# A change to a kernel

A Trainium2 kernel in Tile. Each change is traced through the code before it is run; then its result is given, and at the end why.

## The inputs

From the reference program:

~~~python
D_MODEL = 1024
BATCH = 1
SEQ = 512
DEPTH = 2
POOL_WINDOWS = (2, 4, 8, 16)
POOL_GROUP = 64
POOL_WIDTH = POOL_GROUP * len(POOL_WINDOWS)
ATTN_HEADS = 4
ATTN_HEAD_DIM = 64
ATTN_WIDTH = ATTN_HEADS * ATTN_HEAD_DIM
IDX_HEADS = 8
IDX_DIM = 64
TOPK_MAX = 256
Q_BLOCK = 128
HGRN_HEADS = 4
HGRN_EXPAND = 128
HGRN_HEAD_V = 128
HGRN_KW = HGRN_HEADS * HGRN_EXPAND
HGRN_VW = HGRN_HEADS * HGRN_HEAD_V
HGRN_CHUNK = 64
KEY_MAX = 1.0 - 1e-6
REL_BUCKETS = 32
REL_MAX_DIST = 128
D_FF = 2816
N_SUB = 3
DN_ALPHA = (2 * DEPTH) ** 0.25
DN_BETA = (8 * DEPTH) ** -0.25
LN_EPS = 1e-5
RMS_EPS = 1e-6
MIX_WIDTH = POOL_WIDTH + ATTN_WIDTH + HGRN_VW
MIX_IN_WIDTHS = (POOL_WIDTH, ATTN_WIDTH, ATTN_WIDTH, ATTN_WIDTH, IDX_HEADS * IDX_DIM, IDX_DIM, IDX_HEADS,
                 HGRN_KW, HGRN_KW, HGRN_VW, HGRN_VW, 3 * D_MODEL)
MIX_IN_WIDTH = sum(MIX_IN_WIDTHS)
MIX_SPLITS = tuple(int(s) for s in np.cumsum(MIX_IN_WIDTHS)[:-1])
kernel_name = 'hybrid_pool_dsa_hgrn2_block'
def setup_inputs(seed: int = 0) -> dict:
    key = jax.random.key(seed)
    ks = jax.random.split(key, 16)
    f32 = jnp.float32
    def n(k, shape):
        return jax.random.normal(k, shape, f32)
    x = n(ks[0], (BATCH, SEQ, D_MODEL))
    c = n(ks[1], (BATCH, D_MODEL))
    w_ada = n(ks[2], (DEPTH, D_MODEL, N_SUB * 3 * D_MODEL)) * (0.3 * D_MODEL ** -0.5)
    b_ada = 0.01 * n(ks[3], (DEPTH, N_SUB * 3 * D_MODEL))
    ln_g = 1.0 + 0.02 * n(ks[4], (DEPTH, N_SUB, D_MODEL))
    ln_b = 0.02 * n(ks[5], (DEPTH, N_SUB, D_MODEL))
    ffn_w_in = n(ks[6], (DEPTH, 2, D_MODEL, 2 * D_FF)) * D_MODEL ** -0.5
    ffn_w_out = n(ks[7], (DEPTH, 2, D_FF, D_MODEL)) * (DN_BETA * D_FF ** -0.5)
    mix_w_in = n(ks[8], (DEPTH, D_MODEL, MIX_IN_WIDTH)) * D_MODEL ** -0.5
    pool_w = n(ks[9], (DEPTH, len(POOL_WINDOWS), POOL_GROUP, POOL_GROUP)) * POOL_GROUP ** -0.5
    pool_scale = 1.0 + 0.02 * n(ks[10], (DEPTH, POOL_WIDTH))
    rel_bias = 0.5 * n(ks[11], (REL_BUCKETS, ATTN_HEADS))
    hgrn_lb = 1.0 + 0.1 * n(ks[12], (DEPTH, HGRN_KW))
    hgrn_norm_g = 1.0 + 0.02 * n(ks[13], (DEPTH, HGRN_VW))
    row_scale = jnp.concatenate([jnp.full((POOL_WIDTH,), POOL_WIDTH ** -0.5, f32),
                                 jnp.full((ATTN_WIDTH,), ATTN_WIDTH ** -0.5, f32),
                                 jnp.full((HGRN_VW,), HGRN_VW ** -0.5, f32)])
    w_branch = n(ks[14], (DEPTH, MIX_WIDTH, D_MODEL)) * row_scale[None, :, None]
    w_out = n(ks[15], (DEPTH, D_MODEL, D_MODEL)) * (DN_BETA * D_MODEL ** -0.5)
    return {'x': x, 'c': c, 'w_ada': w_ada, 'b_ada': b_ada, 'ln_g': ln_g, 'ln_b': ln_b,
            'ffn_w_in': ffn_w_in, 'ffn_w_out': ffn_w_out, 'mix_w_in': mix_w_in,
            'pool_w': pool_w, 'pool_scale': pool_scale, 'rel_bias': rel_bias,
            'hgrn_lb': hgrn_lb, 'hgrn_norm_g': hgrn_norm_g, 'w_branch': w_branch, 'w_out': w_out}
def setup_inputs(seed=0):
    import zlib
    import numpy as np
    out = dict(_drawn_inputs(seed))
    spreads = {}
    factors = {'b_ada': 5.652,
     'pool_scale': 8.0,
     'hgrn_lb': 8.0,
     'hgrn_norm_g': 28.593,
     'rel_bias': 3.987}
    for name, (base, spread) in spreads.items():
        noise = np.random.default_rng([zlib.crc32(name.encode()), seed]).standard_normal(out[name].shape)
        drawn = base * np.exp(spread * noise) if base else spread * noise
        out[name] = __import__('jax').numpy.asarray(drawn.astype(out[name].dtype))
    for name, factor in factors.items():
        out[name] = (out[name] * factor).astype(out[name].dtype)
    return out
~~~

## The kernel

This version passes the check below. Parts that the changes do not touch are left out, as marked.

~~~python
import math
from contextlib import ExitStack
import numpy as np
import concourse.bass as bass
import concourse.tile as tile
from concourse import mybir
from concourse._compat import with_exitstack
F32 = mybir.dt.float32
F32R = mybir.dt.float32r
U8 = mybir.dt.uint8
AF = mybir.ActivationFunctionType
ALU = mybir.AluOpType
AX = mybir.AxisListType
P = 128
D = 1024
T = 512
DEPTH = 2
DFF = 2816
KT = D // P
NTOK = T // P
NFF = DFF // P
NH = 4
IH = 8
SLOTS = 75
ALPHA = (2 * DEPTH) ** 0.25
LN_EPS = 1e-5
RMS_EPS = 1e-6
KEY_MAX = 1.0 - 1e-6
IDX_SCALE = (64 ** -0.5) * (8 ** -0.5)
TOPK = 128
HALVES = (slice(0, 64), slice(64, 128))
ADA_EVERY = 17000.0
NEG = -1e30
FAR = -3.0e38
MARK = -3.4e38
BW = 640
C_A, C_Q, C_V, C_QI, C_KI, C_HQ, C_HF, C_HI, C_HG, C_G = 0, 256, 768, 1024, 1536, 1608, 2120, 2632, 3144, 3656
K_ID, K_SUM, K_CM, K_RS, K_RC, K_IW, K_OH = 0, 128, 256, 768, 1280, 1312, 1314
K_MK = K_OH + BW
K_END = K_MK + P + 2 * 256
def shape_constants():
    k = np.zeros((P, K_END), np.float32)
    p = np.arange(P)
    k[:, K_ID:K_ID + P] = np.eye(P)
    k[:, K_SUM:K_SUM + P] = p[:, None] % 32 == p[None, :] % 32
    k[:, K_CM + 384:K_CM + 512] = np.where(p[None, :] <= p[:, None], 0.0, FAR)
    k[:, K_RS:K_RS + T] = (np.arange(T) % 8 != 0)[None, :]
    for g, w in enumerate((2, 4, 8, 16)):
        r = slice(64 * (g % 2), 64 * (g % 2) + 64)
# ... lines 50 to 59 left out
    for n, w in enumerate((8, 16)):
        right = p[(p // w) % 2 == 1]
        lv = (p[:, None] // (2 * w) == right[None, :] // (2 * w)) & ((p[:, None] // w) % 2 == 0)
        m[:, P + 256 * n:P + 256 * (n + 1)] = np.tile(lv, (1, 4))
    return k
class Task:
    def __init__(self, gen, t):
        self.gen, self.t, self.want, self.done = gen, t, None, False
class Pace:
    SLACK = {"V": 2500.0, "S": 2500.0, "G": 4000.0}
    MARGIN = 700.0
    def __init__(self, tc):
        self.tc = tc
        self.clk = {"PE": 0.0, "V": 0.0, "S": 0.0, "G": 0.0}
        self.tasks, self.cur, self.free, self.ticks = [], None, 4, 0
    def cost(self, e, op, n, f32):
        if e == "PE":
            return 147.0 if op == "transpose" else (4.0 * n if f32 else max(n, 256)) / 2.4
        if e == "V":
            return 65.0 + n / (1.92 if op in ("tensor_scalar", "tensor_copy") else 0.96)
        if e == "S":
            return 190.0 + n / 1.4
        return 90.0 + n * (1.0 if op == "tensor_scalar" else 2.2)
    def op(self, e, name, aps, f32, ins):
        n = max(math.prod(a.shape[1:]) for a in aps)
        t0 = self.cur.t if self.cur else self.clk["PE"]
        end = max(self.clk[e], t0) + self.cost(e, name, n, f32)
        self.clk[e] = end
        if self.cur:
            self.cur.t = end + 100.0
            if e == "PE":
                self.tc.keep_in_program_order(ins)
    def spawn(self, gen, delay=0.0):
        task = Task(gen, self.clk["PE"] + delay)
        self.tasks.append(task)
        return task
    def ready(self, task):
        if task.want == "PE":
            return self.clk["PE"] >= task.t + self.MARGIN
        if task.want == "bank":
            return self.free > 0
        if task.want is None:
            return True
        if task.want == "tick":
            return self.ticks > task.seen
        if callable(task.want):
            return task.want()
        return self.clk[task.want] <= self.clk["PE"] + self.SLACK[task.want]
    def step(self, task):
        self.cur = task
        try:
            task.want, task.seen = next(task.gen), self.ticks
        except StopIteration:
            task.done = True
            self.tasks.remove(task)
        self.cur = None
    def tick(self):
        if self.cur is None:
            self.ticks += 1
            for task in list(self.tasks):
                while not task.done and self.ready(task):
                    self.step(task)
    def join(self, *tasks):
        while not all(t.done for t in tasks):
            self.tick()
            if not all(t.done for t in tasks):
                self.clk["PE"] += 200.0
class Paced:
    def __init__(self, pace, eng, name):
        self.pace, self.eng, self.name = pace, eng, name
    def __getattr__(self, op):
        f = getattr(self.eng, op)
        def call(*a, **k):
            ins = f(*a, **k)
            if op != "dma_start":
                out = [k["out"] if "out" in k else a[0]]
                if self.name != "PE":
                    out += [v for v in (*a, *k.values()) if hasattr(v, "shape")]
                self.pace.op(self.name, op, out, self.name == "PE" and a[1].dtype == F32, ins)
            return ins
        return call
# ... lines 141 to 162 left out
):
    nc = tc.nc
    pace = Pace(tc)
    V, S, G, PE = (Paced(pace, e, n) for e, n in ((nc.vector, "V"), (nc.scalar, "S"), (nc.gpsimd, "G"), (nc.tensor, "PE")))
    cp = ctx.enter_context(tc.tile_pool(name="cp", bufs=1))
    wp = ctx.enter_context(tc.tile_pool(name="wp", bufs=SLOTS))
    rp = ctx.enter_context(tc.tile_pool(name="rp", bufs=2))
    hp = ctx.enter_context(tc.tile_pool(name="hp", bufs=3))
    sp = ctx.enter_context(tc.tile_pool(name="sp", bufs=8))
    mp = ctx.enter_context(tc.tile_pool(name="mp", bufs=2))
    pm = ctx.enter_context(tc.tile_pool(name="pm", bufs=4, space=bass.MemoryType.PSUM))
    pq = ctx.enter_context(tc.tile_pool(name="pq", bufs=4, space=bass.MemoryType.PSUM))
    dp = ctx.enter_context(tc.tile_pool(name="dp", bufs=1, space=bass.MemoryType.DRAM))
    def slot(name, dt=F32):
        return wp.tile([P, T], dt, name=name, tag="w")
    def bank(name):
        return pm.tile([P, 512], F32, name=name, tag="mm")
    def sbank(name):
        return pq.tile([P, 512], F32, name=name, tag="sm")
    def claim(name):
        while pace.free == 0:
            yield "bank"
        pace.free -= 1
        return sbank(name)
    def drop():
        pace.free += 1
    def small(w, name):
        return sp.tile([P, w], F32, name=name, tag="s%d" % w)
    kc = cp.tile([P, K_OH], F32, name="kc")
# ... lines 192 to 195 left out
    mk = cp.tile([P, P + 512], U8, name="mk")
    mhalf = cp.tile([P, 4], F32, name="mhalf")
    V.memset(mhalf, -0.5)
    ones = cp.tile([P, 1], F32, name="ones")
    V.memset(ones, 1.0)
    def load_masks():
        nc.sync.dma_start(kc[:, K_CM:K_OH], consts[:, K_CM:K_OH])
        for o in (0, 320):
            mf = slot("mf")
            nc.sync.dma_start(mf[:, 0:320], consts[:, K_MK + o:K_MK + o + 320])
            G.tensor_copy(mk[:, o:o + 320], mf[:, 0:320])
    def rows_T(srcs, n, dst):
        r = slot("rows")
        o = 0
        for ap, m in srcs:
            nc.sync.dma_start(r[o:o + m, 0:P], ap)
            o += m
        def turn():
            ps = sbank("ps_rows")
            PE.transpose(ps[:, 0:n], r[0:n, 0:P], ident[0:n, 0:n])
            tc.keep_in_program_order(V.tensor_copy(dst, ps[:, 0:n]))
        return turn
    condT = cp.tile([P, 8], F32, name="condT")
    rows_T([(c.rearrange("o (r p) -> (o r) p", p=P), 8)], 8, condT)()
    S.activation(condT, condT, AF.Silu)
    badaT = cp.tile([P, 144], F32, name="badaT")
    parT = cp.tile([P, 20], F32, name="parT")
    psT, ngT, lbT = parT[:, 0:4], parT[:, 4:12], parT[:, 12:20]
    def early_params():
        turns = [rows_T([(b_ada[l:l + 1].rearrange("l (r p) -> (l r) p", p=P), 72)], 72, badaT[:, 72 * l:72 * l + 72])
                 for l in range(DEPTH)]
        turns.append(rows_T([(pool_scale.rearrange("l (r p) -> (l r) p", p=P), 4),
                (hgrn_norm_g.rearrange("l (r p) -> (l r) p", p=P), 8),
                (hgrn_lb.rearrange("l (r p) -> (l r) p", p=P), 8)], 20, parT))
        return turns
    modT = {}
    def load_raw(src, k, w, name):
        r = rp.tile([P, k, w], F32, name=name, tag="raw")
        nc.sync.dma_start(r, src.rearrange("(k p) c -> p k c", p=P))
        return r
    def ada_chunk(l, j, q, red):
        acc = slot("ada_acc")
        c0 = j * 3072 + q * 512
        raw = []
        def load():
            k = len(raw)
            if k < KT:
                raw.append(slot("ada_raw"))
                tc.keep_in_program_order(nc.sync.dma_start(raw[k], w_ada[l, k * P:k * P + P, c0:c0 + 512]))
        for k in range(3):
            load()
        t = pace.clk["PE"] + 3000.0
        yield lambda: pace.clk["PE"] >= t
        for k in range(KT):
            load()
            yield "V"
            if k == 0:
                V.tensor_scalar(acc, raw[k], condT[:, 0:1], None, op0=ALU.mult)
            else:
                V.scalar_tensor_tensor(acc, raw[k], condT[:, k:k + 1], acc, op0=ALU.mult, op1=ALU.add)
# ... lines 256 to 259 left out
    def ada_sum(l, j, q0, n, red):
        if (l, j) not in modT:
            modT[l, j] = mp.tile([P, 24], F32, name="modT", tag="modT", bufs=4)
        pace.cur.t += 14000.0
        yield "PE"
        ps = yield from claim("ps_ada")
# ... lines 266 to 272 left out
    def gate_bc(l, j):
        g = small(8, "gt")
        V.tensor_scalar(g, modT[l, j][:, 16:24], 0.5, 0.5, op0=ALU.mult, op1=ALU.add)
        yield "PE"
        ps = yield from claim("ps_gt")
        PE.transpose(ps[0:8, 0:P], g, ident)
        row = mp.tile([8, P], F32, name="grow", tag="grow")
        S.activation(row, ps[0:8, 0:P], AF.Copy)
        drop()
        d = dp.tile([1, D], F32, name="gd_%d_%d" % (l, j))
        G.dma_start(d.rearrange("o (r p) -> (o r) p", p=P), row)
        gate_d[l, j] = d
    gate_d, ada_t, ada_at = {}, {}, [0.0]
    def ada(l, j, qs):
        red = mp.tile([P, 64], F32, name="red", tag="red")
        q0 = qs[0]
        for q in qs:
            yield lambda: pace.clk["PE"] >= ada_at[0]
            ada_at[0] = pace.clk["PE"] + ADA_EVERY
            yield from ada_chunk(l, j, q, red[:, (q - q0) * 16:(q - q0) * 16 + 16])
            if q in (3, 5):
                yield from ada_sum(l, j, q0, q + 1 - q0, red)
                q0 = 4
        yield from gate_bc(l, j)
    def bcast(row, name):
        res = []
        for h in range(2):
            b = slot(name)
            nc.sync.dma_start(b, row[:, h * 512:h * 512 + 512].broadcast_to([P, 512]))
            res.append(b)
        return res
    def split(src, shape):
        hi = hp.tile(shape, F32R, name="whi", tag="hi")
        lo = hp.tile(shape, F32R, name="wlo", tag="lo")
        S.activation(hi, src, AF.Copy)
        V.tensor_tensor(lo, src, hi.bitcast(F32), op=ALU.subtract)
        return hi, lo
    def split_slot(src, name):
        hi, lo = slot(name + "h", F32R), slot(name + "l", F32R)
        S.activation(hi, src, AF.Copy)
        V.tensor_tensor(lo, src, hi.bitcast(F32), op=ALU.subtract)
        return hi, lo
    def split_rows(src):
        return tuple(zip(*(split_slot(src[:, i], "wk") for i in range(2))))
    def row(w, i, cs):
        return w[i][:, cs] if isinstance(w, tuple) else w[:, i, cs]
    def mm3(ps, st, mv, first, last):
        (sh, sl), (mh, ml) = st, mv
        PE.matmul(ps, sh, mh, start=first, stop=False)
        PE.matmul(ps, sh, ml, start=False, stop=False)
        PE.matmul(ps, sl, mh, start=False, stop=last)
        pace.tick()
    def proj_T(wt, xs, ps, k0=0, nk=KT, tok=slice(0, T)):
        for k in range(k0, k0 + nk):
            mm3(ps, (wt[0][:, k], wt[1][:, k]), (xs[k][0][:, tok], xs[k][1][:, tok]), k == k0, k == k0 + nk - 1)
    def once(f):
        got = []
        def get():
            if not got:
                got.append(f())
            return got[0]
        return get
    def col_units(Wd, c0, n, fns, w=256, raw=None):
        for o in range(0, n, w):
            r = (lambda: raw) if raw is not None else once(lambda o=o: load_raw(Wd[:, c0 + o:c0 + o + min(w, n - o)], KT, min(w, n - o), "raw"))
            for u in range(0, min(w, n - o), P):
                cw = min(P, n - o - u)
                yield (lambda r=r, u=u, cw=cw: split(r()[:, :, u:u + cw], [P, KT, cw])), fns[(o + u) // P]
    def row_units(pairs, nk, Wd, n, w, consume, tail=4):
        for dh in range(n):
            ps, held = [], []
            for k0 in range(0, nk, 4):
                kn = min(4, nk - k0)
                r = once(lambda k0=k0, kn=kn, dh=dh: load_raw(Wd[k0 * P:(k0 + kn) * P, dh * w:dh * w + w], kn, w, "raw_d"))
                for o in range(0, kn, 2):
                    def mm(wt, kb=k0 + o, dh=dh, ps=ps, held=held):
                        if not ps:
                            ps += [bank("ps_d") for _ in range(NTOK)]
                        held.append((kb, wt))
                        if nk - tail <= kb < nk - 2:
                            return
                        for t in range(NTOK):
                            tt = slice(t * P, t * P + P)
                            for kb_, (hi, lo) in held:
                                for i in range(2):
                                    ah, al = pairs[kb_ + i]
                                    mm3(ps[t][:, 0:w], (ah[:, tt], al[:, tt]), (row(hi, i, slice(0, w)), row(lo, i, slice(0, w))), kb_ + i == 0, kb_ + i == nk - 1)
                            if kb == nk - 2:
                                consume(dh, t, ps[t])
                        held.clear()
                    kept = n > 1 and dh == n - 1 and k0 + o >= nk - tail
                    yield (lambda r=r, o=o, kept=kept: split_rows(r()[:, o:o + 2]) if kept else split(r()[:, o:o + 2], [P, 2, w])), mm
    xt = [[None, None] for _ in range(NTOK)]
    def load_x(q):
        for t in range(NTOK):
            if q % 2 == 0:
                xt[t][q // 2] = slot("x")
            c0 = q % 2 * 256
            tc.keep_in_program_order(nc.sync.dma_start(xt[t][q // 2][:, c0:c0 + 256], x[0, t * P:t * P + P, q * 256:q * 256 + 256]))
    modT[0, 0] = mp.tile([P, 24], F32, name="modT", tag="modT", bufs=4)
    gb0 = cp.tile([P, 8], F32, name="gb0")
    raw0 = {}
    def pairs0(a):
        return a.rearrange("p (n c) -> p n c", n=2)
    def load_first(q):
        for k in range(KT):
            raw0[q, k] = slot("ada0")
            tc.keep_in_program_order(nc.sync.dma_start(pairs0(raw0[q, k]),
                                                       pairs0(w_ada[0, k * P:k * P + P, 0:2 * D])[:, :, 256 * q:256 * q + 256]))
    def ada_first(q):
        pin = tc.keep_in_program_order
        acc = slot("ada_acc")
        def chain():
            for k in range(KT):
                pin(V.tensor_scalar(acc, raw0[q, k], condT[:, k:k + 1], None, op0=ALU.mult) if k == 0 else
                    V.scalar_tensor_tensor(acc, raw0[q, k], condT[:, k:k + 1], acc, op0=ALU.mult, op1=ALU.add))
        def finish():
            ps, mod = sbank("ps_ada"), modT[0, 0]
            for r in range(4):
                pin(PE.matmul(ps[:, r:r + 1], acc[:, r * P:r * P + P], ones, start=True, stop=True))
            pin(V.tensor_tensor(pairs0(mod[:, 0:16])[:, :, 2 * q:2 * q + 2], pairs0(ps[:, 0:4]),
                                pairs0(badaT[:, 0:16])[:, :, 2 * q:2 * q + 2], op=ALU.add))
            pin(V.tensor_scalar(gb0[:, 2 * q:2 * q + 2], mod[:, 8 + 2 * q:10 + 2 * q], 1.0, None, op0=ALU.add))
        return chain, finish
    load_first(0)
    param_turns = early_params()
    lnT = cp.tile([P, 96], F32, name="lnT")
    omlb = cp.tile([P, 8], F32, name="omlb")
    def late_params():
        load_masks()
        rows_T([(ln_g.rearrange("l j (r p) -> (l j r) p", p=P), 48), (ln_b.rearrange("l j (r p) -> (l j r) p", p=P), 48)], 96, lnT)()
        pin = tc.keep_in_program_order
        mx, e, sm = small(4, "lbm"), small(8, "lbe"), small(4, "lbs")
        pin(V.tensor_tensor(mx, lbT[:, 0:4], lbT[:, 4:8], op=ALU.max))
# ... lines 407 to 413 left out
        pin(V.tensor_tensor(sm, e[:, 0:4], e[:, 4:8], op=ALU.add))
        pin(V.tensor_tensor(omlb[:, 4:8], sm, e[:, 0:4], op=ALU.subtract))
        pin(V.tensor_tensor(omlb[:, 0:4], e[:, 0:4], e[:, 0:4], op=ALU.subtract))
        pin(V.tensor_scalar(omlb, omlb, -1.0, 1.0, op0=ALU.mult, op1=ALU.add))
    bias_r = dp.tile([NH, BW], F32, name="bias_r")
    bias_d = dp.tile([NH, P * BW], F32, name="bias_d")
    def make_bias():
# ... lines 421 to 423 left out
        rb = mp.tile([32, NH], F32, name="rb", tag="rb", bufs=1)
        nc.sync.dma_start(rb, rel_bias)
        pace.cur.t += 5000.0
        for n, (o, w) in enumerate(((0, 512), (512, 128))):
# ... lines 428 to 430 left out
            sb = slot("rbo")
            S.activation(sb[0:NH, 0:w], ps[0:NH, 0:w], AF.Copy)
            drop()
            nc.sync.dma_start(bias_r[:, o:o + w], sb[0:NH, 0:w])
        for h in range(NH):
            nc.sync.dma_start(bias_d[h].rearrange("(p f) -> p f", f=BW), bias_r[h:h + 1, :].broadcast_to([P, BW]))
    def prep_scales(l, j):
        gb = small(16, "gb")
        mod = modT[l, j]
        o = (l * 3 + j - 1) * 8
        V.scalar_tensor_tensor(gb[:, 0:8], mod[:, 8:16], 1.0, lnT[:, o:o + 8], op0=ALU.add, op1=ALU.mult)
        V.scalar_tensor_tensor(gb[:, 8:16], mod[:, 8:16], 1.0, lnT[:, 48 + o:56 + o], op0=ALU.add, op1=ALU.mult)
        V.tensor_tensor(gb[:, 8:16], gb[:, 8:16], mod[:, 0:8], op=ALU.add)
        return gb
    def prep_half(gb, xs, half, ks=range(KT)):
        for k2 in ks[::2]:
# ... lines 447 to 453 left out
            for k in (k2, k2 + 1):
                hm = mp.tile([P, 256], F32, name="hm", tag="hm", bufs=4)
                pv = ps[:, (k - k2) * 256:(k - k2) * 256 + 256]
                if k % 2:
                    S.activation(hm, pv, AF.Identity, scale=gb[:, k:k + 1], bias=gb[:, 8 + k:9 + k])
                else:
                    V.tensor_scalar(hm, pv, gb[:, k:k + 1], gb[:, 8 + k:9 + k], op0=ALU.mult, op1=ALU.add)
                hh, ll = (a[:, half * 256:half * 256 + 256] for a in xs[k])
                S.activation(hh, hm, AF.Copy)
                V.tensor_tensor(ll, hm, hh.bitcast(F32), op=ALU.subtract)
            drop()
            pace.cur.t = t0
    nxt = {}
    def begin_next(l, j, half):
        l, j = (l, j + 1) if j < 2 else (l + 1, 0)
        if l == DEPTH:
            return
        if half == 0:
            if (l, j) in ada_t:
                pace.join(ada_t[l, j])
            xs = [(slot("xh", F32R), slot("xl", F32R)) for _ in range(KT)]
            nxt[l, j] = [xs, prep_scales(l, j)]
        xs, gb = nxt[l, j][0:2]
        nxt[l, j].append(pace.spawn(prep_half(gb, xs, half), max(0.0, max(pace.clk["V"], pace.clk["G"]) - pace.clk["PE"])))
    def entry(l, j, xs, units, evict):
        ws, pss = [], []
        def first(wt, i):
            if i == 0:
                xs.extend(nxt[l, j][0])
                pace.join(nxt[l, j][2])
            ws.append(wt)
            pss.append(bank("ps_e"))
            m = wt[0].shape[2]
            proj_T(wt, xs, pss[i][0:m, 0:256], tok=slice(0, 256))
# ... lines 488 to 494 left out
        for i, (sp_, _) in enumerate(units):
            yield sp_, (lambda wt, i=i: first(wt, i))
    def entry0(xs, Wd, raws, evict):
        pin = tc.keep_in_program_order
        rawx = [[slot("rawx").rearrange("p (k c) -> p k c", k=4) for _ in range(2)] for _ in range(2)]
        def load_w(q):
            rows = slice(256 * q, 256 * q + 256)
            for o, r in zip((0, DFF), raws):
                pin(nc.sync.dma_start(r[:, 2 * q:2 * q + 2], Wd[rows, o:o + 256].rearrange("(k p) c -> p k c", p=P)))
            for o, r in zip((256, DFF + 256), rawx):
                pin(nc.sync.dma_start(r[q // 2][:, q % 2 * 2:q % 2 * 2 + 2], Wd[rows, o:o + P].rearrange("(k p) c -> p k c", p=P)))
        load_x(0)
# ... lines 507 to 514 left out
        for n in range(3):
            ws.append([(a[:, 0:4], a[:, 4:8]) for a in (hp.tile([P, KT, P], F32R, name="w" + t, tag=t) for t in ("hi", "lo"))])
        for n in range(3):
            ws.append([[slot("we", F32R).rearrange("p (k c) -> p k c", k=4) for _ in range(2)] for _ in range(2)])
        steps = [ada_first(q) for q in range(4)]
        pxs = {}
        def transposed(k):
            pxs[k] = sbank("ps_x")
            for t in range(NTOK):
                pin(PE.transpose(pxs[k][:, t * P:t * P + P], xt[t][k // 4][:, (k % 4) * P:(k % 4) * P + P], ident))
        def modulated(q):
            for k in (2 * q, 2 * q + 1):
                a = slot("hm")
                pin(S.activation(a, pxs[k], AF.Identity, scale=gb0[:, k:k + 1], bias=modT[0, 0][:, k:k + 1]))
                pin(S.activation(xs[k][0], a, AF.Copy))
                pin(V.tensor_tensor(xs[k][1], a, xs[k][0].bitcast(F32), op=ALU.subtract))
        def weights(q):
            kr = slice(q % 2 * 2, q % 2 * 2 + 2)
            for n, (hi, lo) in enumerate(ws):
                src = raws[n % 2][:, 2 * q:2 * q + 2, n // 2 * P:n // 2 * P + P] if n < 4 else rawx[n % 2][q // 2][:, kr]
                pin(S.activation(hi[q // 2][:, kr], src, AF.Copy))
                pin(V.tensor_tensor(lo[q // 2][:, kr], src, hi[q // 2][:, kr].bitcast(F32), op=ALU.subtract))
        def products(k, ns):
            for n in ns:
                hi, lo = (a[k // 4][:, k % 4] for a in ws[n])
                for i, (a, b) in enumerate(((hi, xs[k][0]), (lo, xs[k][0]), (hi, xs[k][1]))):
                    pin(PE.matmul(pss[n], a, b, start=k == 0 and i == 0, stop=k == KT - 1 and i == 2))
        steps[0][0]()
        for turn in param_turns:
# ... lines 544 to 562 left out
    def affine(l, j):
        gr = bcast(ln_g[l, j:j + 1], "lng")
        br = bcast(ln_b[l, j:j + 1], "lnb")
        for t in range(NTOK):
            for h in range(2):
                G.tensor_tensor(xt[t][h], xt[t][h], gr[h], op=ALU.mult)
                G.tensor_tensor(xt[t][h], xt[t][h], br[h], op=ALU.add)
    def finish(t, mv, rstd, gr, br):
        nb = small(1, "nb")
        V.scalar_tensor_tensor(nb, mv[:, 0:1], -1.0, rstd, op0=ALU.mult, op1=ALU.mult)
        a, b = xt[t]
        S.activation(b, b, AF.Identity, scale=rstd, bias=nb)
        e = V if t == NTOK - 1 else G
        e.tensor_tensor(b, b, gr[1], op=ALU.mult)
        V.scalar_tensor_tensor(a, a, mv[:, 0:1], gr[0], op0=ALU.subtract, op1=ALU.mult)
        V.scalar_tensor_tensor(a, a, rstd, br[0], op0=ALU.mult, op1=ALU.add)
        e.tensor_tensor(b, b, br[1], op=ALU.add)
        for h in range(2):
            nc.sync.dma_start(out[0, t * P:t * P + P, h * 512:h * 512 + 512], xt[t][h])
    def residual_norm(l, j):
        stats, gate, fin = {}, [], []
        final = l == DEPTH - 1 and j == 2
        def consume(dh, t, ps):
            if not gate:
                gate.extend(bcast(gate_d.pop((l, j)), "gate"))
            if t not in stats:
                stats[t] = mp.tile([P, 2, 6], F32, name="stats", tag="stats", bufs=4)
                if final and not fin:
                    fin.extend((bcast(ln_g[l, j:j + 1], "lng"), bcast(ln_b[l, j:j + 1], "lnb")))
            tmp = slot("tmp")
# ... lines 593 to 595 left out
            if dh == 1:
                mv = small(2, "mv")
                V.bn_aggr(out=mv, in_=stats[t])
                rstd = small(1, "rstd")
                G.tensor_scalar(rstd, mv[:, 1:2], LN_EPS, None, op0=ALU.add)
                G.tensor_tensor(rstd, rstd, mhalf[:, 0:1], op=ALU.pow)
                if final:
# ... lines 603 to 609 left out
    def ffn(l, f, background):
# ... lines 611 to 613 left out
        def evict(n, ps):
            if n == 0:
                background()
            if n % 2 == 0:
                gate_ps[n // 2] = ps
                return
            s = slot("s")
            S.activation(s, gate_ps.pop(n // 2), AF.Silu)
            V.tensor_tensor(s, s, ps, op=ALU.mult)
            hT.append(split_slot(s, "h"))
        def run(n):
            def mm(wt):
                ps = bank("ps_f")
                proj_T(wt, xs, ps)
                evict(n, ps)
            return mm
        units = []
        raws = (None, None) if l + j else [rp.tile([P, KT, 256], F32, name="raw", tag="raw") for _ in range(2)]
        for i in (range(0, NFF, 2) if l + j else range(3, NFF, 2)):
            m = min(2, NFF - i)
            g, u = (list(col_units(W1, o + i * P, m * P, [run(2 * (i + a) + b) for a in range(m)])) for b, o in enumerate((0, DFF)))
            units += [v for pair in zip(g, u) for v in pair]
        if l + j:
            yield from entry(l, j, xs, units[0:3], evict)
        else:
            entry0(xs, W1, raws, evict)
        yield from units[3 if l + j else 0:]
        yield from row_units(hT, NFF, W2, 2, 512, residual_norm(l, j), 6)
    def mixer(l):
        xs = []
        W = mix_w_in[l]
        st = {}
        kiT, qiT, qT, kT, iv, hq, ya, yb, yc = [], [], [], [], [], {}, [], [], []
        tasks = {}
        def run(fn):
            def mm(wt):
                ps = bank("ps_m")
                m = wt[0].shape[2]
                proj_T(wt, xs, ps[0:m])
                fn(ps)
            return mm
        def take_ki(ps):
            wi, kh, kl = slot("wi"), slot("kih", F32R), slot("kil", F32R)
            S.activation(wi[64:72], ps[64:72], AF.Copy)
            for r in HALVES:
                S.activation(kh[r], ps[0:64], AF.Copy)
            for r in HALVES:
                V.tensor_tensor(kl[r], ps[0:64], kh[0:64].bitcast(F32), op=ALU.subtract)
            kiT.extend((wi, kh, kl))
            st["wiN"] = mp.tile([P, NTOK, IH], F32, name="wiN", tag="wiN")
        def take_qi(ps):
            for o, r in enumerate(HALVES):
                q = slot("qiT", F32R)
                S.activation(q[r], ps[r], AF.Copy)
                V.tensor_tensor(q[HALVES[1 - o]], ps[r], q[r].bitcast(F32), op=ALU.subtract)
                qiT.append(q)
            if len(qiT) == IH:
                tasks["idx"] = pace.spawn(indexer(st, *kiT, qiT), 600.0)
        def take_qk(n, ps):
            if n < 2:
                for o, r in enumerate(HALVES):
                    q = slot("qT", F32R)
                    S.activation(q[r], ps[r], AF.Copy, scale=0.125)
                    V.scalar_tensor_tensor(q[HALVES[1 - o]], ps[r], 0.125, q[r].bitcast(F32), op0=ALU.mult, op1=ALU.subtract)
                    qT.append(q)
                return
            for r in HALVES:
                kh, kl = slot("kh", F32R), slot("kl", F32R)
                for r2 in HALVES:
                    S.activation(kh[r2], ps[r], AF.Copy)
                for r2 in HALVES:
                    V.tensor_tensor(kl[r2], ps[r], kh[r].bitcast(F32), op=ALU.subtract)
                kT.append((kh, kl))
            if n == 3:
                tasks["att"] = pace.spawn(attention(l, qT, kT, st, tasks["idx"], yb))
        def take_v(dh, t, ps):
            if t == 0:
                st["v"] = [slot("vN"), slot("vN2")]
            S.activation(st["v"][t // 2][:, (t % 2) * 256:(t % 2) * 256 + 256], ps[:, 0:256], AF.Copy)
        def take_i(dh, t, ps):
            v = slot("iv")
            S.activation(v, ps, AF.Copy)
            iv.append(v)
        def take_h(kind, h, ps):
            o = slot("hproj")
            S.activation(o, ps, AF.Sigmoid if kind == "f" else AF.Silu, scale=-1.0 if kind == "f" else 1.0)
            hq[kind, h] = o
            if kind == "f":
                tasks[h] = pace.spawn(hgrn_head(l, h, hq["q", h], o, hq["g", h], iv, yc), 600.0)
        def take_a(g2, ps):
            a = slot("a")
            S.activation(a, ps, AF.Copy)
            tasks["a", g2] = pace.spawn(pool_branch(l, g2, a, ya), 600.0)
        gates = {}
        def take_g(d, b, ps):
            g = slot("gate")
            S.activation(g, ps, AF.Tanh, scale=0.5)
            gates[d, b] = g
        merged, ys = [], []
        def branch(d):
            def mm(wt):
                if not ys:
                    pace.join(*tasks.values())
                    ys.extend(ya + yb + [y for _, y in sorted(yc, key=lambda y: y[0])])
                m = None
                for b, (k0, nk) in enumerate(((0, 2), (2, 2), (4, 4))):
                    ps = bank("ps_br")
                    proj_T(wt, ys, ps, k0=k0, nk=nk)
                    g = gates.pop((d, b))
                    V.scalar_tensor_tensor(g, g, 1.0, ps, op0=ALU.add, op1=ALU.mult)
                    if m is not None:
                        G.tensor_tensor(g, g, m, op=ALU.add)
                    m = g
                merged.append(split_slot(m, "mg"))
            return mm
        def gate_units(i):
            for b in range(3):
                yield from col_units(W, C_G + b * D + i * 256, 256,
                                     [run(lambda ps, d=2 * i + o, b=b: take_g(d, b, ps)) for o in range(2)])
        first = list(col_units(W, C_KI, 72, [None])) + list(col_units(W, C_QI, 512, [run(take_qi)] * 4))
        yield from entry(l, 1, xs, first[0:3], lambda n, ps: take_ki(ps) if n == 0 else take_qi(ps))
        yield from first[3:]
        yield from row_units(xs, KT, W[:, C_HI:C_HI + 512], 1, 512, take_i)
        for h2 in range(2):
            for kind, base in (("q", C_HQ), ("g", C_HG), ("f", C_HF)):
                yield from col_units(W, base + h2 * 256, 256,
                                     [run(lambda ps, kind=kind, h=2 * h2 + o: take_h(kind, h, ps)) for o in range(2)])
        yield from col_units(W, C_A, 256, [run(lambda ps, g2=g2: take_a(g2, ps)) for g2 in range(2)])
        yield from row_units(xs, KT, W[:, C_V:C_V + 256], 1, 256, take_v)
        yield from col_units(W, C_Q, 512, [run(lambda ps, n=n: take_qk(n, ps)) for n in range(4)])
        yield from gate_units(0)
        yield from gate_units(1)
        for i in range(4):
            yield from col_units(w_branch[l], i * 256, 256, [branch(2 * i), branch(2 * i + 1)])
            if i + 2 < 4:
                yield from gate_units(i + 2)
        yield from row_units(merged, KT, w_out[l], 2, 512, residual_norm(l, 1), 6)
    def indexer(st, wi, kh, kl, qiT):
        t0 = pace.cur.t
        yield "PE"
        ps = yield from claim("ps_wi")
        for t in range(NTOK):
            PE.transpose(ps[:, t * IH:t * IH + IH], wi[64:72, t * P:t * P + P], ident[64:72, 64:72])
        V.tensor_scalar(st["wiN"].rearrange("p t h -> p (t h)"), ps[:, 0:NTOK * IH], IDX_SCALE, None, op0=ALU.mult)
        drop()
        sel = st["sel"] = [slot("sel") for _ in range(NTOK)]
        V.tensor_scalar(sel[0][:, 0:P], cm[:, T - P:T], 0.0, NEG, op0=ALU.is_lt, op1=ALU.mult)
        for b in range(1, NTOK):
            w = (b + 1) * P
            sc = sel[b]
            for h in range(IH):
                pace.cur.t = t0
                yield "V"
                yield "PE"
                ps = yield from claim("ps_sc")
                for i, kk in enumerate((kh, kl)):
                    PE.matmul(ps[:, 0:w], qiT[h][:, b * P:b * P + P], kk[:, 0:w], start=i == 0, stop=i == 1)
                r = slot("relu")
                S.activation(r[:, 0:w], ps[:, 0:w], AF.Relu)
                drop()
                V.scalar_tensor_tensor(sc[:, 0:w], r[:, 0:w], st["wiN"][:, b, h:h + 1], cm[:, T - w:T] if h == 0 else sc[:, 0:w],
                                       op0=ALU.mult, op1=ALU.add)
        for r in range(TOPK // 8):
            for b in range(1, NTOK):
                w = (b + 1) * P
                yield "V"
                m8 = small(8, "m8")
                V.max(out=m8, in_=sel[b][:, 0:w])
                V.match_replace(out=sel[b][:, 0:w], in_to_replace=m8, in_values=sel[b][:, 0:w], imm_value=MARK)
        for b in range(1, NTOK):
            w = (b + 1) * P
            V.tensor_scalar(sel[b][:, 0:w], sel[b][:, 0:w], MARK, NEG, op0=ALU.is_gt, op1=ALU.mult)
    def hgrn_head(l, h, qf, sg, sgate, iv, yc):
        om = omlb[:, 4 * l + h:4 * l + h + 1]
        A = slot("lf")
        yield "V"
        V.tensor_scalar(A, sg, om, KEY_MAX, op0=ALU.mult, op1=ALU.min)
        S.activation(A, A, AF.Ln, scale=-1.0, bias=1.0)
        key = sg
        G.tensor_scalar(key, sg, om, None, op0=ALU.mult)
        yield "V"
        V.tensor_tensor_scan(A, rs_mask, A, 0.0, op0=ALU.mult, op1=ALU.add)
        A3 = A.rearrange("p (b e) -> p b e", e=8)
        Eq, Ek, Pd, Sd = slot("Eq"), slot("Ek"), slot("Pd"), slot("Sd")
        bc = [P, T // 8, 8]
        G.tensor_tensor(Eq.rearrange("p (b e) -> p b e", e=8), A3, A3[:, :, 3:4].broadcast_to(bc), op=ALU.subtract)
        S.activation(Ek, Eq, AF.Exp, scale=-1.0)
        S.activation(Eq, Eq, AF.Exp)
        yield "V"
        V.tensor_tensor(Eq, Eq, qf, op=ALU.mult)
        V.tensor_tensor(Ek, Ek, key, op=ALU.mult)
        G.tensor_tensor(Sd.rearrange("p (b e) -> p b e", e=8), A3[:, :, 7:8].broadcast_to(bc), A3, op=ALU.subtract)
        S.activation(Sd, Sd, AF.Exp)
        S.activation(Pd, A, AF.Exp)
        sT = slot("sT")
        G.memset(sT, 0.0)
        yield "PE"
        ps = yield from claim("ps_b")
        for c in range(4):
            cs = slice(c * P, c * P + P)
            PE.matmul(ps[:, cs], Ek[:, cs], Eq[:, cs], start=True, stop=True)
        s4 = sT.rearrange("p (c t) -> p c t", c=4)
        V.copy_predicated(s4, mk[:, 0:P].rearrange("p (o t) -> p o t", o=1).broadcast_to([P, 4, P]), ps.rearrange("p (c t) -> p c t", c=4))
        drop()
        def halves(a, m):
            return a.rearrange("p (b two m) -> p b two m", two=2, m=m)
        kk = slot("kk")
        for n, m in enumerate((8, 16, 32, 64)):
            yield "V"
            nb = T // (2 * m)
            if m >= 32:
                kk = slot("kc")
            qq = slot("qq") if m < 32 else kk[:, 256:512]
            if m == 8:
                V.tensor_tensor(kk, key, Sd, op=ALU.mult)
            else:
                V.tensor_tensor(halves(kk, m)[:, :, 0, :] if m < 32 else kk[:, 0:256].rearrange("p (b m) -> p b m", m=m), halves(key, m)[:, :, 0, :], halves(Sd, m)[:, :, 0, :], op=ALU.mult)
            q3 = qq[:, 0:256].rearrange("p (b m) -> p b m", m=m)
            V.tensor_tensor(q3, halves(qf, m)[:, :, 1, :], halves(Pd, m)[:, :, 1, :], op=ALU.mult)
            Ph, Sh = halves(Pd, m), halves(Sd, m)
            G.tensor_tensor(Sh[:, :, 0, :], Sh[:, :, 0, :], Ph[:, :, 1, m - 1:m].broadcast_to([P, nb, m]), op=ALU.mult)
            G.tensor_tensor(Ph[:, :, 1, :], Ph[:, :, 1, :], Ph[:, :, 0, m - 1:m].broadcast_to([P, nb, m]), op=ALU.mult)
            yield "PE"
            ps = yield from claim("ps_l")
            sw = P if m < 32 else 64
            for c in range(4):
                PE.matmul(ps[0:sw, c * 64:c * 64 + 64], kk[:, c * sw:c * sw + sw], qq[:, c * 64:c * 64 + 64], start=True, stop=True)
            src = ps[:, 0:256].rearrange("p (b m) -> p b m", m=m)
            dst = halves(sT, m)[:, :, 1, :]
            if m < 32:
                V.copy_predicated(dst, mk[:, P + 256 * n:P + 256 * n + 256].rearrange("p (b m) -> p b m", m=m), src)
            elif m == 32:
                S.activation(dst[0:32, 0::2], src[0:32, 0::2], AF.Copy)
                V.tensor_copy(dst[64:96, 1::2], src[32:64, 1::2])
            else:
                S.activation(dst[0:64], src[0:64], AF.Copy)
            drop()
        yield "V"
        kS, qP = slot("kS"), slot("qP")
        V.tensor_tensor(kS[:, 0:384], key[:, 0:384], Sd[:, 0:384], op=ALU.mult)
        V.tensor_tensor(qP[:, 128:512], qf[:, 128:512], Pd[:, 128:512], op=ALU.mult)
        yield "PE"
        ps = yield from claim("ps_kt")
        for c in range(3):
            PE.transpose(ps[:, c * P:c * P + P], kS[:, c * P:c * P + P], ident)
        kT = slot("kT")
        S.activation(kT[:, 0:384], ps[:, 0:384], AF.Copy)
        drop()
        yield "PE"
        ps = yield from claim("ps_st")
        hv = slice(h * P, h * P + P)
        for c in range(3):
            PE.matmul(ps[:, c * P:c * P + P], kT[:, c * P:c * P + P], iv[c][:, hv], start=True, stop=True)
        st = slot("st")
        V.tensor_copy(st[:, 0:P], ps[:, 0:P])
        for c in (1, 2):
            V.scalar_tensor_tensor(st[:, c * P:c * P + P], st[:, c * P - P:c * P], Pd[:, c * P + 127:c * P + 128],
                                   ps[:, c * P:c * P + P], op0=ALU.mult, op1=ALU.add)
        drop()
        yield "PE"
        po = yield from claim("ps_o")
        for c in range(4):
            cs = slice(c * P, c * P + P)
            PE.matmul(po[:, cs], sT[:, cs], iv[c][:, hv], start=True, stop=(c == 0))
            if c:
                PE.matmul(po[:, cs], qP[:, cs], st[:, c * P - P:c * P], start=False, stop=True)
        sq = slot("sq")
        S.activation(sq, po, AF.Square)
# ... lines 882 to 884 left out
        G.tensor_tensor(ss, ss, mhalf, op=ALU.pow)
        on = slot("on")
# ... lines 887 to 890 left out
        ps = yield from claim("ps_y")
        for c in range(4):
            PE.transpose(ps[:, c * P:c * P + P], on[:, c * P:c * P + P], ident)
        y = slot("y")
        V.scalar_tensor_tensor(y, ps, ngT[:, 4 * l + h:4 * l + h + 1], sgate, op0=ALU.mult, op1=ALU.mult)
        drop()
        yc.append((h, split_slot(y, "yc")))
    def pool_branch(l, g2, a, ya):
        s = a
# ... lines 900 to 914 left out
        pw = mp.tile([P, P], F32, name="pw", tag="pw")
# ... lines 916 to 922 left out
        y = slot("yap")
        S.activation(y, pp, AF.Copy, scale=psT[:, 2 * l + g2:2 * l + g2 + 1])
        drop()
        ya.append(split_slot(y, "ya"))
    def attention(l, qT, kT, st, idx, yb):
        yield lambda: idx.done
        t0 = max(pace.clk["V"], pace.clk["PE"]) + 500.0
        sel, vN = st["sel"], st["v"]
        bt = []
        for h in range(NH):
            b = slot("bt")
            nc.sync.dma_start(b, bias_d[h][127:127 + P * (BW - 1)].rearrange("(p f) -> p f", f=BW - 1)[:, 0:512])
            bt.append(b)
        yt = [slot("yb"), slot("yb2")]
        def block(b):
            pace.cur.t = t0
            w = (b + 1) * P
            po = yield from claim("ps_ao")
            sums = small(4, "sums")
            for h in range(NH):
                yield "G"
                lg = slot("lg")
                G.tensor_tensor(lg[:, 0:w], bt[h][:, T - w:T], sel[b][:, 0:w], op=ALU.add)
                yield "V"
                yield "PE"
                ps = yield from claim("ps_at")
                for i in range(2):
                    PE.matmul(ps[:, 0:w], qT[h][:, b * P:b * P + P], kT[h][i][:, 0:w], start=i == 0, stop=i == 1)
                mx = small(1, "amx")
                V.tensor_tensor_reduce(lg[:, 0:w], ps[:, 0:w], lg[:, 0:w], 1.0, -3.4e38, ALU.add, ALU.max, accum_out=mx)
                drop()
                V.tensor_scalar(mx, mx, -1.0, None, op0=ALU.mult)
                S.activation(lg[:, 0:w], lg[:, 0:w], AF.Exp, bias=mx, accum_out=sums[:, h:h + 1])
                yield "PE"
                pt = yield from claim("ps_pt")
                for jj in range(b + 1):
                    PE.transpose(pt[:, jj * P:jj * P + P], lg[:, jj * P:jj * P + P], ident)
                pT = slot("pT")
                S.activation(pT[:, 0:w], pt[:, 0:w], AF.Copy)
                drop()
                yield "PE"
                for jj in range(b + 1):
                    PE.matmul(po[:, h * 64:h * 64 + 64], pT[:, jj * P:jj * P + P],
                              vN[jj // 2][:, (jj % 2) * 256 + h * 64:(jj % 2) * 256 + h * 64 + 64], start=(jj == 0), stop=(jj == b))
            V.reciprocal(sums, sums)
            on = slot("aon")
            V.tensor_tensor(on[:, 0:256].rearrange("p (h e) -> p h e", h=4), po[:, 0:256].rearrange("p (h e) -> p h e", h=4),
                            sums.rearrange("p (h o) -> p h o", o=1).broadcast_to([P, 4, 64]), op=ALU.mult)
            drop()
            yield "PE"
            pt = yield from claim("ps_ot")
            for h2 in range(2):
                PE.transpose(pt[:, h2 * P:h2 * P + P], on[:, h2 * P:h2 * P + P], ident)
            for h2 in range(2):
                S.activation(yt[h2][:, b * P:b * P + P], pt[:, h2 * P:h2 * P + P], AF.Copy)
            drop()
        pair = []
        for b in range(NTOK):
            pair.append(pace.spawn(block(b)))
            yield lambda: sum(not p.done for p in pair) < 2
        yield lambda: all(p.done for p in pair)
        yb.extend(split_slot(yt[h2], "yb") for h2 in range(2))
    def background(l, f):
        def go():
            if f == 0:
                def chain():
                    if l == 0:
                        yield from ada(0, 0, (4, 5))
                        yield from make_bias()
                    yield from ada(l, 1, range(6))
                ada_t[l, 1] = pace.spawn(chain())
                def after():
                    yield lambda: ada_t[l, 1].done
                    yield from ada(l, 2, range(6))
                ada_t[l, 2] = pace.spawn(after())
            elif l + 1 < DEPTH:
                ada_t[l + 1, 0] = pace.spawn(ada(l + 1, 0, range(6)))
        return go
    def trunk():
        for l in range(DEPTH):
            yield from ffn(l, 0, background(l, 0))
            yield from mixer(l)
            yield from ffn(l, 1, background(l, 1))
    held = None
    for sp_, mm in trunk():
        wt = sp_() if sp_ else None
        if held:
            held[1](held[0])
        held = (wt, mm)
    held[1](held[0])
_INS = ['x', 'c', 'w_ada', 'b_ada', 'ln_g', 'ln_b', 'ffn_w_in', 'ffn_w_out', 'mix_w_in', 'pool_w', 'pool_scale',
        'rel_bias', 'hgrn_lb', 'hgrn_norm_g', 'w_branch', 'w_out']
_OUTS = [((1, 512, 1024), 'float32')]
def kernel(**inputs):
# ... lines 1017 to 1023 left out
    for name, a in arrays.items():
        args.append(nc.dram_tensor(name, a.shape, mybir.dt.from_np(a.dtype), kind="ExternalInput").ap())
    for i, (shape, dtype) in enumerate(_OUTS):
        dt = mybir.dt.from_np(np.dtype(dtype))
        args.append(nc.dram_tensor(f"out_{i}_dram", shape, dt, kind="ExternalOutput").ap())
# ... lines 1029 to 1034 left out
~~~

## The check

Each version is built for the chip and then run in the instruction-level simulator with its race detector on. The run must end, and the outputs must be finite and agree with the reference within bounds. A version can fail by a data race, a semaphore race, a deadlock, NaN or inf, wrong values, a read of memory that it has not written, or a refusal by the build. The simulator fills memory that was never written with NaN and refuses most reads of bytes that still belong to an earlier tile. Tile gives a tile its slot at its first write; tiles of one tag take their slots in the order in which the code first writes them, while other ready work may be reordered; a deadlock over slots is found when the kernel is built.

## Change 1, to the kernel above

~~~diff
--- before.py
+++ after.py
@@ -684,12 +684,12 @@
                 for r2 in HALVES:
                     V.tensor_tensor(kl[r2], ps[r], kh[r].bitcast(F32), op=ALU.subtract)
                 kT.append((kh, kl))
-            if n == 3:
-                tasks["att"] = pace.spawn(attention(l, qT, kT, st, tasks["idx"], yb))
         def take_v(dh, t, ps):
             if t == 0:
                 st["v"] = [slot("vN"), slot("vN2")]
             S.activation(st["v"][t // 2][:, (t % 2) * 256:(t % 2) * 256 + 256], ps[:, 0:256], AF.Copy)
+            if t == NTOK - 1:
+                tasks["att"] = pace.spawn(attention(l, qT, kT, st, tasks["idx"], yb))
         def take_i(dh, t, ps):
             v = slot("iv")
             S.activation(v, ps, AF.Copy)
@@ -698,8 +698,23 @@
             o = slot("hproj")
             S.activation(o, ps, AF.Sigmoid if kind == "f" else AF.Silu, scale=-1.0 if kind == "f" else 1.0)
             hq[kind, h] = o
-            if kind == "f":
-                tasks[h] = pace.spawn(hgrn_head(l, h, hq["q", h], o, hq["g", h], iv, yc), 600.0)
+            if kind == "f" and h % 2:
+                tasks["decay", h] = pace.spawn(decays(h - 1, h), 600.0)
+        def decays(*hs):
+            As = []
+            for h in hs:
+                yield "V"
+                A = slot("lf")
+                V.tensor_scalar(A, hq["f", h], omlb[:, 4 * l + h:4 * l + h + 1], KEY_MAX, op0=ALU.mult, op1=ALU.min)
+                As.append(A)
+            for A in As:
+                tc.keep_in_program_order(S.activation(A, A, AF.Ln, scale=-1.0, bias=1.0))
+            for h in hs:
+                f = hq["f", h]
+                S.activation(f, f, AF.Copy, scale=omlb[:, 4 * l + h:4 * l + h + 1])
+            for h, A in zip(hs, As):
+                yield lambda: h % 2 == 0 or tasks[h - 1].done
+                tasks[h] = pace.spawn(hgrn_head(l, h, hq["q", h], hq["f", h], hq["g", h], iv, yc, A))
         def take_a(g2, ps):
             a = slot("a")
             S.activation(a, ps, AF.Copy)
@@ -739,8 +754,8 @@
                 yield from col_units(W, base + h2 * 256, 256,
                                      [run(lambda ps, kind=kind, h=2 * h2 + o: take_h(kind, h, ps)) for o in range(2)])
         yield from col_units(W, C_A, 256, [run(lambda ps, g2=g2: take_a(g2, ps)) for g2 in range(2)])
+        yield from col_units(W, C_Q, 512, [run(lambda ps, n=n: take_qk(n, ps)) for n in range(4)])
         yield from row_units(xs, KT, W[:, C_V:C_V + 256], 1, 256, take_v)
-        yield from col_units(W, C_Q, 512, [run(lambda ps, n=n: take_qk(n, ps)) for n in range(4)])
         yield from gate_units(0)
         yield from gate_units(1)
         for i in range(4):
@@ -783,14 +798,7 @@
         for b in range(1, NTOK):
             w = (b + 1) * P
             V.tensor_scalar(sel[b][:, 0:w], sel[b][:, 0:w], MARK, NEG, op0=ALU.is_gt, op1=ALU.mult)
-    def hgrn_head(l, h, qf, sg, sgate, iv, yc):
-        om = omlb[:, 4 * l + h:4 * l + h + 1]
-        A = slot("lf")
-        yield "V"
-        V.tensor_scalar(A, sg, om, KEY_MAX, op0=ALU.mult, op1=ALU.min)
-        S.activation(A, A, AF.Ln, scale=-1.0, bias=1.0)
-        key = sg
-        G.tensor_scalar(key, sg, om, None, op0=ALU.mult)
+    def hgrn_head(l, h, qf, key, sgate, iv, yc, A):
         yield "V"
         V.tensor_tensor_scan(A, rs_mask, A, 0.0, op0=ALU.mult, op1=ALU.add)
         A3 = A.rearrange("p (b e) -> p b e", e=8)
~~~

### Trace

**1. The hunks, in order.**
- `take_qk`: the `n == 3` spawn of `attention` goes.
- `take_v`: the spawn returns at `t == NTOK - 1`. It reads `qT`, `kT`, `st`, `tasks["idx"]`.
- `take_h`: on "f" with odd h it spawns `decays(h - 1, h)` under key `("decay", h)`. `decays` is new: slots "lf" (tag "w", [128, 512] fp32), a VectorE `tensor_scalar`, a pinned ScalarE Ln, an in-place ScalarE Copy with a per-partition scale, then spawns of the heads.
- Unit order: the four C_Q column units now precede the C_V row units.
- `hgrn_head`: loses its first six lines and takes `key` and `A` as arguments. No PSUM bank or semaphore is named.

**2. Does `take_v` spawn with everything filled?** `row_units(xs, KT, ..., 1, 256, take_v)` yields kb = 0, 2, 4, 6. With `tail=4`, kb = 4 is held, and kb = 6 runs both and calls `consume(0, t, ps[t])` for t = 0, 1, 2, 3. At t = 0 the two v slots are made. Tokens 0 and 1 write columns 0:256 and 256:512 of the first, and 2 and 3 those of the second. The spawn follows the fourth write. The outer loop `if held: held[1](held[0])` runs each unit's matmuls in yield order, so Q units n = 0 to 3 are traced before the first V unit. `qT` has 4 entries and `kT` has 4 pairs. `tasks["idx"]` is set in `take_qi` when `len(qiT) == IH`, much earlier. Every name exists, so this move is sound.

**3. Are the inputs of `decays` present?** For each h2 the kinds run q, g, f. `hq[kind, h] = o` precedes the test on f. At h = 1 the entries q, g and f for heads 0 and 1 are present; at h = 3 those for heads 2 and 3. Head 0 no longer starts on its own, but `decays(0, 1)` starts it.

**4. Values and the in-place write.** Per head, `A = min(f*om, KEY_MAX)`, then `A = Ln(1 - A)`, then `f = Copy(f*om)`. These are the removed formulas, with the last product moved from GpSimd to ScalarE. Could the Copy overwrite f before the VectorE read of it? The read is traced first, in `V.tensor_scalar(A, hq["f", h], ...)`, and Tile orders a later write of the same tile after it. Later reads of `key` are traced in `hgrn_head`, after the Copy. The scale is `[P, 1]` in SBUF; the Trainium skill's ScalarE page allows per-partition pointer operands for scale. Missing data cannot come in: `A` is fully written before Ln.

**5. The pinned Ln pair.** Each Ln depends on its own VectorE write, both traced before either Ln. Printed pinned ScalarE work elsewhere is in `entry0`, traced before the mixer. A pin in trace order therefore points only backwards and by itself makes no cycle.

**6. The closure over h.** `yield lambda: h % 2 == 0 or tasks[h - 1].done` is evaluated while the generator is suspended, so h is the current one. For h = 0 it is true at once. `tasks[0]` is then stored, and for h = 1 the lambda waits for `tasks[0].done`. `spawn` appends during a tick, whose loop iterates over `list(self.tasks)`, so the new task runs on the next tick. Heads 2 and 3 behave alike, independently of 0 and 1.

**7. Does `pace.join(*tasks.values())` miss a head?** The values are captured at the call. If a decay task is still waiting then, `tasks[3]` is absent, and `ys` could come out short: `proj_T` with `k0=4, nk=4` needs ys[7]. When is the call? After f3 come 2 A units, 4 Q units, 4 V units and 12 gate units. A column unit is 24 matmuls of 512/2.4 = 213 ns in the pace model, about 5.1 µs. That gives 18 units, some 92 µs, plus about 10 µs for V. Head 2 must end within that, not head 3, since `tasks[3]` need only be spawned. A head costs roughly 10 µs of modelled VectorE and 10 µs of modelled GpSimd time, plus PE margins. The indexer's 96 ranking ops of about 270 to 600 ns compete, but began earlier. The capture looks safe by a fair margin, although the pace is not proved by this estimate.

**8. Slots of tag "w", 75 in all.** Does serialising within a pair raise the peak? Formerly heads 0 and 1 could both hold Eq, Ek, Pd, Sd, sT, kk and qq. Now the second of a pair holds only q, g, f and "lf" until the first ends, four slots instead of about ten, but holds them longer. Around the Q units: `xt` 8, `xs` 16, `iv` 4, `sel` 4, up to 12 for `qT` and `kT`, one finished head 2, two running heads about 9 each, one waiting head 4. That is 68. `ya` and the ada chunks (one acc and a few raws) can add several, though not all of these coincide: `kT` fills only at the last two Q units. This is tight, and whether it stays below 75 depends on the pacing and on omitted lines, so the total cannot be formed exactly. The old version with Q after V held the 12 slots about 10 µs less; the two v slots now arrive later in exchange.

**9. Slots during gates.** Twelve gate slots join `xs`, `xt`, `qT`, `kT`, `bt` 4, `yt` 2, v 2 and some `yc`. An unfinished second head here would press on the limit: a tile whose first write waits on a release that cannot come before that write would deadlock at build. Per step 7 the heads have 30 µs or more before the gates begin. The question remains open, as a risk rather than a finding.

**10. PSUM.** `claim` and `drop` in `hgrn_head` are untouched, and `decays` claims nothing. Fewer heads run together, so demand on the four "sm" banks does not rise.

**11. Omitted lines of `hgrn_head`.** They might still name `om` or `sg`; the printed lines after the scan use only `key`. Nothing printed shows a stale name.

**12. Weighing.** No wrong operand, order or value follows from the printed code. The riskiest new access is the in-place `S.activation(f, f, AF.Copy, ...)`, closed by the earlier traced `V.tensor_scalar` and Tile's ordering. The main remaining danger is a slot deadlock from longer-held head tiles; the wait on `tasks[h - 1].done` limits working sets within a pair. The forecast is that the version passes, with a deadlock at build as the likeliest alternative.

Verdict before the run: it passes the check (chance of passing: 62 in 100).

### Result

The version deadlocked.

~~~text
DeadlockException: Deadlock detected!
Tile qq_5145 (needed by I-5147, InstTensorTensor from kernel.py::133) is waiting for a slot of tag 'w' of pool 'wp' (bufs=75); all of that tag's slots are held by Pd_4996, Pd_5078, Sd_4997, Sd_5079, bt_4980, bt_4982, bt_4984, bt_4986, gate_5041, gate_5093, hproj_3939, hproj_4027, hproj_4112, hproj_4197, hproj_4287, hproj_4366, iv_3791, iv_3814, iv_3834, iv_3854, kh_4657, kh_4663, kh_4731, kh_4737, kk_5115, kl_4658, kl_4664, kl_4732, kl_4738, lg_5059, lg_5064, qT_4530, qT_4533, qT_4580, qT_4583, sT_5006, sT_5091, sel_3554, sel_3555, sel_3556, sel_3557, vN2_4856, vN_4855, x_133, x_135, x_137, x_ [cut]
Tile raw_5850 (needed by I-5851, InstDMACopy from kernel.py::234) is waiting for a slot of tag 'raw' (without tag= or offset=, a tile's tag is its name) of pool 'rp' (bufs=2); all of that tag's slots are held by raw_5559, raw_5710.
Tile ps_m_5428 (needed by I-5429, InstMatmult from kernel.py::133) is waiting for a slot of tag 'mm' of pool 'pm' (bufs=4); all of that tag's slots are held by ps_m_5099, ps_m_5158, ps_m_5221, ps_m_5329.
Tile whi_5635 (needed by I-5637, InstActivation from kernel.py::133) is waiting for a slot of tag 'hi' of pool 'hp' (bufs=3); all of that tag's slots are held by whi_5325, whi_5424, whi_5561.
If the tiles on a line above must be live at the same time, raise bufs= for their tag or give some of them another tag.
  line 1037, in kernel: with tile.TileContext(nc) as tc:
~~~

## Trying a fix

Step 9 left this open; step 7's spare time was not there. `qq_5145` finds all 75 slots held, among them 2 `Pd`, 2 `Sd`, 2 `sT`, one `kk` and 6 `hproj`: three inputs for each of two unfinished heads, likely 1 and 3. Attention's 4 `bt` and 2 `lg` and 2 `gate` tiles hold more; the list is cut at `x_`. `yield lambda: h % 2 == 0 or tasks[h - 1].done` starts the odd heads only after the even ones, so they meet attention and the gates, whose tiles outlive them. The other three messages are likely consequences. A repair must finish the heads before the gates. Joining there keeps the pairs, their wait and the unit order; it precedes `take_v`, hence attention, since a unit's products run one unit late.

~~~diff
--- before.py
+++ after.py
@@ -757,4 +757,6 @@
         yield from col_units(W, C_Q, 512, [run(lambda ps, n=n: take_qk(n, ps)) for n in range(4)])
         yield from row_units(xs, KT, W[:, C_V:C_V + 256], 1, 256, take_v)
+        pace.join(tasks["decay", 1], tasks["decay", 3])
+        pace.join(*(tasks[h] for h in range(4)))
         yield from gate_units(0)
         yield from gate_units(1)
~~~

At the join x 8, xs 16, iv 4, sel 4, Q and K 12 and likely ya 4 make 48; two finished heads add 4 and two running ones at most about 18, so 70 of 75. Afterwards the head inputs, their work tiles and iv are free before attention and 12 gates arrive. Joining the decay tasks first makes all four head keys exist. The remaining risk is attention lagging behind the gates, where a full set of both would exceed 75. Chance of passing: 77 in 100.

The patched version passed the check.

The run confirms that tracing all four heads before the gates removes the slot deadlock; the version was not run on a chip. The patch cures the fault and closes step 7's short capture, but gives up interleaving unfinished heads with gate products. "A repair must finish the heads before the gates" claims too much: the kernel before change 1 passes without such a join. The total of 70 rests on likely counts, leaves out the ada chunks that step 8 names, and does not take the fullest state: with two heads running and two waiting, about 18 and 8 slots make 74 with the other 48.

## Why change 1 failed

The check's text decides it: tiles of one tag are first written in code order, so a later `w` tile cannot overtake the one that waits, and a holder whose last reader lies behind such a tile stays. Before the change `take_h` spawned each head at its own "f" unit, and no head waited for a sibling to be done before its first instruction.

On a chip. The build stops while the instructions are being ordered, so no program exists and nothing reaches a chip.

The trace in hindsight. Step 9 went wrong: "the heads have 30 µs or more before the gates begin" treats that interval as enough for two serial heads, although step 6 had shown that the second head of each pair starts only when the first is done. Step 7 counted about 20 µs of modelled VectorE and GpSimd work per head, yet dismissed the indexer because it "began earlier". Its 96 ranking operations cost 332 to 598 ns in the pace model, not from 270; they average 65 + 384/0.96 = 465 ns, about 45 µs of VectorE time, and the heads' `yield "V"` waits on that clock.

Step 8 summed the slots at the Q units and reached 68. Step 9 named the danger of an unfinished head but formed no sum for its own phase and left out `lg`, although `slot("lg")` is printed. Step 12's claim that the wait "limits working sets within a pair" missed that the same wait moves a head's working set into the attention phase.

Step 1 miscounts the lines that `hgrn_head` loses: the diff removes seven from its body, not six, which does not bear on the result.

Step 7 also took the short capture as a matter of pacing. In the patched version the joins on both decay tasks and then on the four heads settle it by order.

To carry over. When a change delays a background task, for instance by making it wait for another, sum the slots of each tag it uses at the later phase into which it may now fall, not only at the phase where it used to run.
